# A change to a kernel

A Trainium2 kernel in Tile. Each change is traced through the code before it is run; then its result is given, and at the end why.

## The inputs

From the reference program:

~~~python
D_MODEL = 1024
BATCH = 1
SEQ = 512
DEPTH = 1
N_META = 16
HEAD_DIM = 64
N_Q_HEADS = D_MODEL // HEAD_DIM
N_KV_HEADS = N_Q_HEADS // 4
Q_PER_KV = N_Q_HEADS // N_KV_HEADS
WINDOW = 128
BLOCK = 128
ATTN_WIDTH = N_Q_HEADS * HEAD_DIM
KV_WIDTH = N_KV_HEADS * HEAD_DIM
SSM_GROUP = 16
SSM_WIDTH = D_MODEL // 2
SSM_GROUPS = SSM_WIDTH // SSM_GROUP
SSM_STATE = 64
D_FF = ((8 * D_MODEL // 3 + 255) // 256) * 256
NORM_EPS = 1e-6
NEG_INF = -1e30
SPLITS = [ATTN_WIDTH, ATTN_WIDTH + KV_WIDTH, ATTN_WIDTH + 2 * KV_WIDTH,
          ATTN_WIDTH + 2 * KV_WIDTH + SSM_WIDTH,
          ATTN_WIDTH + 2 * KV_WIDTH + SSM_WIDTH + D_MODEL]
IN_WIDTH = SPLITS[-1] + D_MODEL
DEPTH_2 = 2
CHUNK = 64
Q_BLOCK = 128
PLE_DIM = 256
MLA_HEADS = 16
MLA_Q_LORA = D_MODEL // 2
MLA_KV_LORA = D_MODEL // 4
MLA_NOPE = 128
MLA_ROPE = 64
MLA_V = 128
ROPE_THETA = 10000.0
GLA_HEADS = 4
GLA_QK = D_MODEL // 2
GLA_VD = D_MODEL
GLA_DK = GLA_QK // GLA_HEADS
GLA_DV = GLA_VD // GLA_HEADS
def setup_inputs(seed=0):
    out = dict(first_inputs(seed))
    for name, value in second_inputs(seed + 1).items():
        if name != "x":
            out[name + "_2"] = value
    return out
def setup_inputs(seed=0):
    import zlib
    import numpy as np
    out = dict(_drawn_inputs(seed))
    spreads = {}
    factors = {'ffn1_norm': 7.078,
     'mix_norm': 8.0,
     'attn_sinks': 8.0,
     'ssm_a_re': 64.0,
     'ssm_a_im': 3.994,
     'ssm_log_step': 4.087,
     'ssm_b_re': 5.618,
     'ssm_b_im': 5.635,
     'ssm_c_re': 5.594,
     'ssm_c_im': 5.57,
     'ffn2_norm': 8.0,
     'final_norm': 3.138,
     'mla_q_norm_2': 8.0,
     'mla_kv_norm_2': 8.0,
     'mla_w_uq_2': 3.306,
     'mla_w_uk_2': 3.645,
     'gla_b_a_2': 6.144,
     'gla_o_norm_2': 40.145,
     'ln1_g_2': 4.588,
     'ln1_b_2': 4.424,
     'ln2_g_2': 4.331,
     'ln2_b_2': 4.477,
     'ffn_conv_b_2': 8.0,
     'ple_b_gate_2': 64.0}
    for name, (base, spread) in spreads.items():
        noise = np.random.default_rng([zlib.crc32(name.encode()), seed]).standard_normal(out[name].shape)
        drawn = base * np.exp(spread * noise) if base else spread * noise
        out[name] = __import__('jax').numpy.asarray(drawn.astype(out[name].dtype))
    for name, factor in factors.items():
        out[name] = (out[name] * factor).astype(out[name].dtype)
    return out
~~~

## The kernel

This version passes the check below. Parts that the changes do not touch are left out, as marked.

~~~python
import math
from contextlib import ExitStack
import numpy as np
import concourse.bacc as bacc
import concourse.bass as bass
import concourse.tile as tile
from concourse import bass_utils, mybir
F32 = mybir.dt.float32
F32R = mybir.dt.float32r
I32 = mybir.dt.int32
AF = mybir.ActivationFunctionType
ALU = mybir.AluOpType
AX = mybir.AxisListType
PSUM = bass.MemoryType.PSUM
DRAM = bass.MemoryType.DRAM
P = 128
D = 1024
KD = D // P
S = 512
NM = 16
T1 = S + NM
DFF = 2816
SEGS = (2, 4, 4, 4, 4, 4)
NEG = -1e30
class Vecs:
    def __init__(self):
        self.col = {}
        self.n = 0
    def add(self, name, n):
        self.col[name] = self.n
        self.n += n
VEC = Vecs()
for _n, _c in (("ffn1_norm", 8), ("mix_norm", 8), ("ffn2_norm", 8), ("final_norm", 8),
               ("mla_q_norm", 4), ("mla_kv_norm", 2), ("ln1_g", 16), ("ln1_b", 16), ("ln2_g", 16), ("ln2_b", 16),
# ... lines 35 to 38 left out
def build(nc, tc, A, out):
    with ExitStack() as es:
        body(nc, tc, A, out, es)
def body(nc, tc, A, out, es):
    cp = es.enter_context(tc.tile_pool(name="cp", bufs=1))
    wp = es.enter_context(tc.tile_pool(name="wp", bufs=2))
    sm = es.enter_context(tc.tile_pool(name="sm", bufs=2))
    zp = es.enter_context(tc.tile_pool(name="zp", bufs=1))
    psp = {}
    dr = es.enter_context(tc.tile_pool(name="dr", bufs=1, space=DRAM))
    V, SC, GP, PE = nc.vector, nc.scalar, nc.gpsimd, nc.tensor
    def tt(o, a, b, op, e=None):
        return (e or V).tensor_tensor(o, a, b, op=op)
    def mul(o, a, b, e=None):
        return tt(o, a, b, ALU.mult, e)
    def add(o, a, b, e=None):
        return tt(o, a, b, ALU.add, e)
    def sub(o, a, b, e=None):
        return tt(o, a, b, ALU.subtract, e)
    def ts(o, a, s1, s2=None, op0=ALU.mult, op1=ALU.add, e=None):
        if s2 is None:
            return (e or V).tensor_scalar(o, a, s1, None, op0=op0)
        return (e or V).tensor_scalar(o, a, s1, s2, op0=op0, op1=op1)
    def stt(o, a, s, b, op0, op1):
        return V.scalar_tensor_tensor(o, a, s, b, op0=op0, op1=op1)
    def act(o, a, f, **kw):
        return SC.activation(o, a, f, **kw)
    def chain(op, prev):
        if prev is None:
            return op()
        with tc.issue_after(prev.ins):
            return op()
    def psm():
        return psp["pool"].tile([P, 2, 512], F32, tag="mm", name="mm", bufs=3)
    def pss(tag="b"):
        tag = tag if tag in psp["tags"] else "b" if "b" in psp["tags"] else "s"
        return psp["pool"].tile([P, 512], F32, tag=tag, name="ps_" + tag, bufs=psp["tags"][tag])
    def banks(**tags):
        if psp:
            psp["cm"].__exit__(None, None, None)
        psp["cm"] = tc.tile_pool(name=f"ps{len(woff)}", bufs=1, space=PSUM)
        psp["pool"] = psp["cm"].__enter__()
        psp["tags"] = tags
# ... lines 82 to 102 stand in the diff
        raw = wp.tile([P, 1024], F32, tag="raw", name="raw", bufs=2)
        nc.sync.dma_start(raw[:, :n], A[name][off:off + P * n].rearrange("(p n) -> p n", p=P))
        hi = wp.tile([P, 1024], F32R, tag="whi", name="whi", bufs=5)
        lo = wp.tile([P, 1024], F32R, tag="wlo", name="wlo", bufs=5)
        chain(lambda: act(hi[:, :n], raw[:, :n], AF.Copy), hold.get("act"))
        chain(lambda: sub(lo[:, :n], raw[:, :n], hi[:, :n].bitcast(F32)), hold.get("dve"))
        ready.setdefault(name, []).append((hi, lo))
    def wload(name, n):
        if not ready.get(name):
            fetch(name, n)
        return ready[name].pop(0)
    C528 = ((0, 264), (264, 528))
    C512 = ((16, 528),)
    CS = ((0, 512),)
    def mm3(o, w, c, m0, x, cols, m=P):
        kt = len(x)
        for k in range(kt):
            a = k * c + m0
# ... lines 121 to 128 stand in the diff
        return o[:m]
    def nat(ws, c, m0, n, x, t0, m):
        o = pss()
        kt = len(x)
        kw_ = kt // len(ws)
        for k in range(kt):
            w, kk_ = ws[k // kw_], k % kw_
            for i, (a, b) in enumerate(((0, 0), (1, 0), (0, 1))):
                PE.matmul(o[:m, :n], x[k][a][:, t0:t0 + m], w[b][:, kk_ * c + m0:kk_ * c + m0 + n],
                          start=(k == 0 and i == 0), stop=(k == kt - 1 and i == 2))
        return o[:m, :n]
    def v2(t):
        return t.rearrange("p (a n) -> p a n", a=2)
    def rsqrt(v, shape, scale, eps):
        x = sm.tile([P, 8], F32, name="rs_x")[:, :shape]
        y = sm.tile([P, 8], F32, name="rs_y")[:, :shape]
        t = sm.tile([P, 8], F32, name="rs_t")[:, :shape]
        u = sm.tile([P, 8], F32, name="rs_u")[:, :shape]
        if scale is None:
            x = v
        else:
            ts(x, v, scale, eps)
        ts(y.bitcast(I32), x.bitcast(I32), -0.5, float(0x5F3759DF))
        mul(t, y, y)
        mul(t, t, x)
        ts(u, t, 0.375, -1.25)
        mul(u, u, t)
        stt(y, u, 1.875, y, ALU.add, ALU.mult)
        mul(t, y, y)
        mul(t, t, x)
        ts(u, t, -0.5, 1.5)
        mul(y, y, u)
        return y
    def split_scaled(src, g, k, n):
        zh = zp.tile([P, n], F32R, name=f"zh{k}")
        zl = zp.tile([P, n], F32R, name=f"zl{k}")
        act(zh, src, AF.Copy, scale=g)
        stt(zl, src, g, zh.bitcast(F32), ALU.mult, ALU.subtract)
        return zh, zl
    def sumsq(tiles):
        acc = zp.tile([P, T1], F32, name="acc")
        n = tiles[0].shape[1]
        for k, t in enumerate(tiles):
            if k == 0:
                act(acc[:, :n], t, AF.Square)
            else:
                sq = zp.tile([P, T1], F32, name="sq", bufs=2)
                act(sq[:, :n], t, AF.Square)
                add(acc[:, :n], acc[:, :n], sq[:, :n], None if k == len(tiles) - 1 else GP)
        return acc[:, :n]
# ... lines 179 to 185 stand in the diff
        m0 = n - S
        pst = pss("s")
        if m0:
            V.memset(pst[:, 4:5], 1.0)
            PE.matmul(pst[:m0, 4:5], acc[:, :m0], ones)
        for j in range(4):
            PE.matmul(pst[:, j:j + 1], acc[:, m0 + j * P:m0 + (j + 1) * P], ones)
        r = rsqrt(pst[:, :5 if m0 else 4], 5 if m0 else 4, scale, eps)
        if R is None:
            R = zp.tile([P, T1], F32, name="R")
        act(R[:, m0:n], bcast(r), AF.Copy)
        if m0:
            pb = pss("s")
            PE.transpose(pb[:, :m0], r[:m0, 4:5].to_broadcast([m0, P]), ident[:m0, :m0])
            act(R[:, :m0], pb[:, :m0], AF.Copy)
        return r, R[:, :n]
    def rms_operand(src, gname, scale, eps):
        z = [split_scaled(t, vcol(gname, k), k, t.shape[1]) for k, t in enumerate(src)]
        acc = sumsq(src)
        r, R = token_rsqrt(acc, scale, eps)
        return z, r, R
    def swiglu(ph, z, R, cols, n, w1n, w3n, w2n, hs, hook=None):
        na = len(cols)
        w = n // na
        v = lambda t: t.rearrange("p (a n) -> p a n", a=na)
        mc = tuple((c0 - cols[0][0], c1 - cols[0][0]) for c0, c1 in cols)
        def down(mids):
            seg = len(mids)
            nt = 8 // seg
            for c in range(8 // nt):
                w2 = wload(w2n, 1024)
                for mo in range(nt):
                    k = c * nt + mo
                    p2 = proj(w2, nt * P, mo * P, mids, mc)[:, :na, :w]
                    stt(v(hs[k]), p2, 0.5, v(hs[k]), ALU.mult, ALU.add)
        pend = None
        for si, seg in enumerate(SEGS):
            mids = []
            for _ in range(seg):
                p1 = proj(wload(w1n, 1024), P, 0, z, cols)[:, :na, :w]
# ... lines 226 to 235 left out
                last = sub(ml, b, mh.bitcast(F32))
# ... lines 237 to 256 left out
    def sincos(pool, x, sh, tag):
        hp = math.pi / 2
        c1 = 1.5703125
# ... lines 260 to 263 left out
        ts(k, k, MAGIC, op0=ALU.subtract)
# ... lines 265 to 273 left out
        ts(cs, cs, 1.0, op0=ALU.add)
        ts(u, k, 0.25, MAGIC)
        ts(u, u, MAGIC, op0=ALU.subtract)
# ... lines 277 to 296 left out
        ts(k, k, MAGIC, op0=ALU.subtract)
# ... lines 298 to 302 left out
        ts(o, o, 1.0, op0=ALU.add)
        ts(k, k, 127.0, op0=ALU.add)
        V.tensor_copy(ki, k)
        ts(ki, ki, 23, op0=ALU.logical_shift_left)
        mul(o, o, ki.bitcast(F32))
        return o
    def cmul(orr, oi, ar, ai, br, bi, t0, t1, e=None):
# ... lines 310 to 315 left out
    def ssm_params(sp):
# ... lines 317 to 324 left out
        t0 = sp.tile(sh, F32, name="st0")
# ... lines 326 to 364 left out
        va = lambda t: t[:, :512].rearrange("p (a c) -> p a c", c=32)
# ... lines 366 to 377 left out
        for hf in range(2):
# ... lines 379 to 423 left out
            for q in range(2):
                bst = sp.tile([P, 4, 2, P], F32, name="bst")
                for hh in range(2):
                    pt = pss()
# ... lines 428 to 444 left out
    def ssm_quarter(q, sp):
# ... lines 446 to 451 left out
        M = sp.tile([P, 4, P], F32, name="M")
# ... lines 453 to 469 left out
        t0, t1, t2, t3 = (sp.tile(sh, F32, name=f"sq{i}") for i in range(4))
        for hf in range(2):
            pb = [pss(), pss()]
# ... lines 473 to 484 left out
        V.tensor_tensor_scan(fl(t1), fl(rho), fl(t0), 0.0, op0=ALU.mult, op1=ALU.add)
        V.tensor_tensor_scan(fl(t3), fl(rho), fl(t2), 0.0, op0=ALU.mult, op1=ALU.add)
# ... lines 487 to 491 left out
        add(t2, t2, t3, GP)
        py = pss()
        for a in range(4):
            o = py[:, a * P:(a + 1) * P]
            PE.matmul(o, M[:, a], U[:, a, 4:], start=True, stop=False)
            PE.matmul(o, G[:, 0, a * P:(a + 1) * P], t0[:, a, 3:131], start=False, stop=False)
            PE.matmul(o, G[:, 1, a * P:(a + 1) * P], t2[:, a, 3:131], start=False, stop=True)
        y0 = sp.tile([P, 512], F32, name="y0", tag="sq1")
        y1 = sp.tile([P, 512], F32, name="y1", tag="sq3")
        act(y0, py, AF.Square)
        ts(y0, y0, 0.044715, 1.0)
        mul(y0, y0, py)
        act(y0, y0, AF.Tanh, scale=math.sqrt(2 / math.pi))
        stt(y1, y0, 1.0, py, ALU.add, ALU.mult)
        yd = y_d[q * P:(q + 1) * P].rearrange("(a e c) (j m) -> e j c a m", a=4, e=2, j=4)
        for e in range(2):
            for j in range(4):
# ... lines 509 to 514 stand in the diff
        swiglu(ph, z, R, C528, T1, "ffn1_w1", "ffn1_w3", "ffn1_w2", h, lambda: next(par, None))
        fetch("w_in", 1024)
    def dump(tiles, n):
        od = out.rearrange("(k p t) -> k p t", p=P, t=n)
        for k, t in enumerate(tiles):
            nc.sync.dma_start(od[k], t)
    z, r, R = rms_operand(h, "mix_norm", 1.0 / D, 1e-6)
    hr = [t[:, NM:] for t in h]
    Rr = R[:, NM:]
    mask = cp.tile([P, 272 + 144], F32, name="mask")
    nc.sync.dma_start(mask, A["mask"])
    sink = cp.tile([P, 16], F32, name="sink")
    nc.sync.dma_start(sink, A["sinks"])
    with tc.tile_pool(name="m1", bufs=1) as mp:
        att = mp.tile([P, 8, S], F32, name="att")
        with tc.tile_pool(name="m2", bufs=1) as ap_:
# ... lines 531 to 553 left out
            for j in range(5):
                c0, m = (0, NM) if j == 0 else (NM + (j - 1) * P, P)
# ... lines 556 to 581 left out
            def scores1(u):
                pp, n = u
                W = 144 if n == 0 else 272
# ... lines 585 to 587 left out
                sc = [ap_.tile([P, 4, 272], F32, name="sc", bufs=3) for _ in range(2)]
                st = [[sm.tile([P, 4], F32, name=f"at{j}{s_}", bufs=2) for j in range(3)] for s_ in range(2)]
                for i in range(4):
                    pq = [pss("q"), pss("q")]
# ... lines 592 to 614 left out
            def turn1(u):
                pp, n = u
                W = 144 if n == 0 else 272
                sc, mt = live.pop(u)
# ... lines 619 to 624 left out
                for s_ in range(2):
                    pT = ap_.tile([P, 2, 512], F32, name="pT", bufs=2)
                    for j in range(1 if n == 0 else 0, 2):
                        pt = pss("t")
                        c0 = W - P if j else NM
# ... lines 630 to 637 left out
            def values1(u):
                pp, n = u
# ... lines 640 to 657 left out
                    gate(zp.tile([P, T1], F32, name="acc" if ui == 5 else "sq", bufs=1 if ui == 5 else 2)[:, :S])
# ... lines 659 to 664 left out
        with tc.tile_pool(name="m3", bufs=2) as gp_:
# ... lines 666 to 677 left out
            for i in range(8):
# ... lines 679 to 681 left out
                stt(ga, ga, 1.0, att[:, i], ALU.add, ALU.mult)
                wg = wload("glu", 1024)
                qa = proj(wg, 256, 0, yo, CS)
                qb = proj(wg, 256, P, yo, CS)
                gb = gp_.tile([P, S], F32, name="gb")
                act(gb, qb[:, 0], AF.Tanh, scale=0.5)
                stt(gb, gb, 1.0, qa[:, 0], ALU.add, ALU.mult)
                stt(gs, gs, 1.0, gb, ALU.add, ALU.mult)
                stt(ga, gs, 0.5, ga, ALU.mult, ALU.add)
                gh = gp_.tile([P, S], F32R, name=f"gh{i}", bufs=1)
                gl = gp_.tile([P, S], F32R, name=f"gl{i}", bufs=1)
                act(gh, ga, AF.Copy)
                sub(gl, ga, gh.bitcast(F32))
                mg.append((gh, gl))
            for k in range(8):
                p = proj(wload("w_out", 1024), P, 0, mg, CS)
                stt(hr[k], p[:, 0], 0.5, hr[k], ALU.mult, ALU.add)
            fetch("ffn2_w1", 1024)
            fetch("ffn2_w3", 1024)
    rpc = tc.tile_pool(name="rp", bufs=1)
    rp = rpc.__enter__()
    cosT = rp.tile([P, S], F32, name="cosT")
    sinT = rp.tile([P, S], F32, name="sinT")
    mmask = rp.tile([P, 4, S], F32, name="mmask")
    def rope_tables(tp):
        yield
        pi = tp.tile([P, S + 4], I32, name="pi")
        nc.sync.dma_start(pi, A["pos"])
        pf = tp.tile([P, S], F32, name="pf")
        V.tensor_copy(pf, pi[:, :S])
        ts(pf, pf, vcol("inv_freq", 0))
        sn, cs = sincos(tp, pf, [P, S], "rt")
        V.tensor_copy(cosT, cs)
        ts(sinT, sn, vcol("rope_sign", 0))
        ts(pi, pi, 6, op0=ALU.arith_shift_right)
        pc = tp.tile([P, S + 4], F32, name="pc")
        V.tensor_copy(pc, pi)
        for b in range(4):
            ts(mmask[:, b], pc[:, :S], pc[:, S + b:S + b + 1], NEG, ALU.is_gt, ALU.mult)
    z, _, R = rms_operand(hr, "ffn2_norm", 1.0 / D, 1e-6)
    with tc.tile_pool(name="rt", bufs=1) as tp, tc.tile_pool(name="f2", bufs=2) as ph:
        rope = rope_tables(tp)
        swiglu(ph, z, R, CS, S, "ffn2_w1", "ffn2_w3", "ffn2_w2", hr, lambda: next(rope, None))
    fetch("mla_in", 1024)
    fetch("mla_in", 1024)
    z, _, R = rms_operand(hr, "final_norm", 1.0 / D, 1e-6)
    for k in range(KD):
# ... lines 729 to 736 stand in the diff
            self.aq = zp.tile([P, T1], F32, name="acc")[:, :S]
            self.ad = pool.tile([P, S], F32, name="ad", bufs=1)
        def put(self, k, m):
            x = self.xs[k]
            if k == 0:
                stt(x, x, self.a, m, ALU.mult, ALU.add)
                pc = pss("s")
# ... lines 744 to 791 stand in the diff
        zl = zp.tile([P, S], F32R, name=f"zl{k}")
        act(zh, x, AF.Copy)
        sub(zl, x, zh.bitcast(F32))
        return zh, zl
    def conv_ffn(li, xs, a, mixer):
        with tc.tile_pool(name=f"cf{li}", bufs=2) as ph:
            pt, pp = [], []
            for k in range(2):
                t = ph.tile([P, S], F32, name="pt", tag="pg")
                nc.sync.dma_start(t, A["pT"].rearrange("(l k p t) -> l k p t", l=2, p=P, t=S)[li, k])
                th = ph.tile([P, S], F32R, name=f"pth{k}", bufs=1)
                tl = ph.tile([P, S], F32R, name=f"ptl{k}", bufs=1)
# ... lines 804 to 822 stand in the diff
            z = close(norm, "ln1", "w_up")
            norm = Norm(ph, xs, 1.0)
            def up(j):
                ts_ = []
                for half in range(2):
                    c = li * 132 + half * NF + j
                    p = proj(wload("w_up", 1024), P, 0, z, CS)[:, 0]
                    t = ph.tile([P, S], F32, name=f"cv{half}")
                    act(t, p, AF.Identity, scale=vcol("conv_w", c + 88), bias=vcol("conv_b", li * 44 + half * NF + j))
                    stt(t[:, 1:], p[:, :S - 1], vcol("conv_w", c + 44), t[:, 1:], ALU.mult, ALU.add)
                    stt(t[:, 2:], p[:, :S - 2], vcol("conv_w", c), t[:, 2:], ALU.mult, ALU.add)
                    ts_.append(t)
                u, g = ts_
                act(g, g, AF.Gelu_apprx_tanh)
                mul(u, u, g, GP if j < NF - 1 else None)
                mh = ph.tile([P, S], F32R, name="mh", bufs=9)
                ml = ph.tile([P, S], F32R, name="ml", bufs=9)
# ... lines 840 to 856 left out
            for si, seg in enumerate(SEGS):
                mids = []
                for _ in range(seg):
                    mids.append(up(j))
# ... lines 861 to 864 left out
                hold.clear()
            down(si, pend)
            hb = sm.tile([P, 8], F32, name="hb")
            ts(hb, vec[:, VEC.col["ple_b"] + li * 8:VEC.col["ple_b"] + li * 8 + 8], 0.5)
            z = close(norm, "ln2", "ple_g")
            for k in range(8):
                p = proj(wload("ple_g", 1024), P, 0, z, CS)[:, 0]
                t = ph.tile([P, S], F32, name="pg")
                act(t, p, AF.Tanh, scale=0.5, bias=hb[:, k:k + 1])
                stt(t, t, 1.0, pp[k], ALU.add, ALU.mult)
# ... lines 875 to 888 stand in the diff
            mul(o, x, cosT)
            for i in range(4):
                a, b = slice(32 * i, 32 * i + 32), slice(32 * (i ^ 1), 32 * (i ^ 1) + 32)
                mul(t[a], x[b], sinT[b])
            add(o, o, t)
        rotate(k1, k2, kr)
        kh = mp.tile([P, S], F32R, name="kh", bufs=1)
        kl = mp.tile([P, S], F32R, name="kl", bufs=1)
        act(kh, k1, AF.Copy)
        sub(kl, k1, kh.bitcast(F32))
        def operand(tiles, gname, scale, pre):
            o = []
            for k, t in enumerate(tiles):
                th = mp.tile([P, S], F32R, name=f"{pre}h{k}", bufs=1)
                tl = mp.tile([P, S], F32R, name=f"{pre}l{k}", bufs=1)
                g = vcol(gname, k)
                act(th, t, AF.Copy, scale=g)
                stt(tl, t, g, th.bitcast(F32), ALU.mult, ALU.subtract)
                o.append((th, tl))
            acc = sumsq(tiles)
            Rk = mp.tile([P, S], F32, name=pre + "R", bufs=1)
            r, _ = token_rsqrt(acc, scale, 1e-5, Rk)
# ... lines 911 to 918 stand in the diff
        pair = {}
        def project(pr_):
            d = pair[pr_] = {}
            w = wload("w_uq", 1024)
            d["q"] = []
            for e in range(2):
                t = mp.tile([P, S], F32, name="qn", bufs=4)
                mul(t, proj(w, 256, e * P, oq, CS)[:, 0], Rq)
                d["q"].append(t)
                yield
            p = proj(wload("w_uq", 512), P, 0, oq, CS)[:, 0]
            qr = mp.tile([P, S], F32, name="qr", bufs=1)
            q2 = mp.tile([P, S], F32, name="q2", bufs=1)
            rotate(qr, q2, p)
            d["r"] = []
            for e in range(2):
                t = mp.tile([P, S], F32R, name=f"qr{e}")
                a, b = slice(64 * e, 64 * e + 64), slice(64 - 64 * e, 128 - 64 * e)
                act(t[a], qr[a], AF.Copy)
                sub(t[b], qr[a], t[a].bitcast(F32))
                d["r"].append(t)
            yield
            w = wload("w_ukv", 1024)
            d["k"] = []
            for e in range(2):
                t = mp.tile([P, S], F32, name="kn", bufs=4)
                mul(t, proj(w, 512, e * P, okv, CS)[:, 0], Rkv)
                d["k"].append(t)
                yield
            vt = d["v"] = mp.tile([P, 4, 256], F32, name="vt")
            for b in range(4):
                p = nat([w], 512, 256, 256, okv, b * P, P)
                act(vt[:, b], p, AF.Copy, scale=rkv[:, b:b + 1])
                yield
        og = {}
        def output(gi, put=None):
            for c in range(4):
                w = wload("mla_o", 1024)
                for mo in range(2):
                    k = c * 2 + mo
                    p = proj(w, 256, mo * P, [og[gi * 4 + i] for i in range(4)], CS)[:, 0]
                    if put:
                        put(k, p)
                    elif gi == 0:
                        stt(hr[k], hr[k], RT2, p, ALU.mult, ALU.add)
                    else:
                        add(hr[k], hr[k], p)
                    yield
        live = {}
        def scores(u):
# ... lines 969 to 977 left out
            sc = mp.tile([P, S], F32, name="sc", bufs=4)
# ... lines 979 to 985 left out
        def turn(u):
            hd_, b = u
            N = (b + 1) * P
            sc = live[u]
            pt = pss("t")
# ... lines 991 to 995 left out
        def values(u):
            hd_, b = u
            e, vt = hd_ % 2, pair[hd_ // 2]["v"]
            if b == 0:
                live[hd_] = pss("o")
            po, pT = live[hd_], live.pop(u)
            for kt in range(b + 1):
                PE.matmul(po[:, b * P:(b + 1) * P], vt[:, kt, e * P:(e + 1) * P], pT[:, kt * P:(kt + 1) * P],
                          start=(kt == 0), stop=(kt == b))
            if b == 3:
                oh = zp.tile([P, S], F32R, name=f"zh{hd_ % 8}")
                ol = zp.tile([P, S], F32R, name=f"zl{hd_ % 8}")
                act(oh, po, AF.Copy)
                sub(ol, po, oh.bitcast(F32))
                og[hd_] = (oh, ol)
        def take(gens, n):
            while n > 0 and gens:
                try:
                    next(gens[0])
                    n -= 1
                except StopIteration:
                    gens.pop(0)
        take([project(0)], 99)
        banks(b=2, q=2, t=2, o=1, s=1)
        units = [(hd_, b) for hd_ in range(16) for b in range(4)]
        nu = len(units)
        pq, oq_ = [], []
        for i in range(nu + 2):
            if i < nu:
                if i % 8 == 0 and i // 8 + 1 < 8:
                    take(pq, 99)
                    pq.append(project(i // 8 + 1))
                scores(units[i])
            take(pq, 1)
            if 1 <= i <= nu:
                turn(units[i - 1])
            if i % 8 == 4:
                take(pq, 1)
            if i % 2 == 1:
                take(oq_, 1)
            if i >= 2:
                values(units[i - 2])
                if (i - 1) % 16 == 0 and i < nu:
                    oq_.append(output((i - 2) // 16))
        take(oq_, 99)
        banks(b=6, s=2)
    rpc.__exit__(None, None, None)
    conv_ffn(0, hr, 1.0, lambda put: take([output(3, put)], 99))
    z = [split(x, k) for k, x in enumerate(hr)]
    with tc.tile_pool(name="g1", bufs=2) as mp:
        gc = mp.tile([P, 2 * P + 8], F32, name="gc", bufs=1)
        nc.sync.dma_start(gc[:, :P + 2], A["gla_c"])
        on = mp.tile([P, D], F32, name="on", bufs=1)
        nc.sync.dma_start(on, A["gla_on"])
        wa2 = mp.tile([17, 512], F32, name="wa2", bufs=1)
        nc.sync.dma_start(wa2, A["gla_a2"])
        p = proj(wload("gla_a", 128), 16, 0, z, CS, m=16)[:, 0]
        aT = mp.tile([17, S], F32, name="aT", bufs=1)
        V.memset(aT, 1.0)
        act(aT[:16], p, AF.Copy)
        L = [mp.tile([P, 2, S], F32, name="L", tag="rg", bufs=4) for _ in range(2)]
        lm = [mp.tile([P, 2, S], F32, name="lm", tag="rg", bufs=4) for _ in range(2)]
        half = lambda t, b: t[b // 2][:, b % 2]
        for b in range(4):
            p = pss("s")
            PE.matmul(p, aT[:, b * P:(b + 1) * P], wa2)
            act(half(L, b), p, AF.Abs)
            ts(half(lm, b), p, 0.0, op0=ALU.min)
# ... lines 1064 to 1075 left out
        pd = pss("s")
# ... lines 1077 to 1090 left out
        vt = mp.tile([P, 4, D], F32, name="gv", bufs=1)
# ... lines 1092 to 1105 left out
        def recur(hh):
            hc = slice(hh * P, (hh + 1) * P)
            prev = None
            po[hh] = []
            for b in range(4):
# ... lines 1111 to 1116 left out
                for c in range(2):
                    n = 2 * b + c
                    s_ = mp.tile([P, 256], F32, name="S", bufs=6)
# ... lines 1120 to 1123 left out
                    prev = s_
# ... lines 1125 to 1175 left out
def chunked(w, kt, c):
    K, M = w.shape
    return np.ascontiguousarray(w.reshape(kt, P, M // c, c).transpose(2, 1, 0, 3)).reshape(-1)
# ... lines 1179 to 1184 left out
def arrays(I):
    f = {k: np.asarray(v) for k, v in I.items()}
    arr = {}
# ... lines 1188 to 1212 left out
    prev = np.where(kj > qi, 0, NEG).astype(np.float32)
# ... lines 1214 to 1216 left out
    ga_ = lambda x: x.reshape(16, 2, 64).transpose(1, 2, 0).reshape(P, 16)
    def blk(x):
        o = np.zeros((2, 64, 16, 2, 16), np.float32)
        x = x.reshape(16, 2, 64, 16)
        for e in range(2):
            o[e, :, :, e] = x[:, e].transpose(1, 0, 2)
        return o.reshape(P, 512)
    ls = np.broadcast_to(f["ssm_log_step"][0][:, None], (32, 64))
    arr["ssm"] = np.concatenate([ga_(f["ssm_a_re"][0]), ga_(f["ssm_a_im"][0]), ga_(ls), blk(f["ssm_b_re"][0]), blk(f["ssm_b_im"][0]),
                                 blk(f["ssm_c_re"][0].transpose(0, 2, 1)), blk(f["ssm_c_im"][0].transpose(0, 2, 1))], 1)
    dm = np.zeros((2, 16, 16, 2, 16), np.float32)
    d = f["ssm_d"][0].reshape(16, 2, 16)
    for e in range(2):
        for c in range(16):
            dm[e, c, :, e, c] = d[:, e, c]
    arr["ssm_dm"] = dm.reshape(32, 512)
    pos = f["positions_2"][0]
# ... lines 1234 to 1240 stand in the diff
    arr["w_uq"] = np.concatenate([chunked(t[:, i], 4, t.shape[2]) for i in range(8) for t in (nope, rope)])
    wk, wv = (f["mla_w_%s_2" % n][0].reshape(256, 8, 256) for n in ("uk", "uv"))
    arr["w_ukv"] = chunked(np.concatenate([wk, wv], 2).reshape(256, 4096), 2, 512)
    arr["mla_o"] = segchunk(f["mla_w_o_2"][0], (4, 4, 4, 4))
    w = f["gla_w_in_2"][0]
    kvr = [segchunk(w[:, c:c + 256], (4, 4)) for c in (*range(1024, 2048, 256), *range(512, 1024, 256), *range(2048, 3072, 256))]
    arr["gla_in"] = np.concatenate([chunked(w[:, :512], 8, P)] + kvr)
    arr["gla_a"] = chunked(w[:, 3072:], 8, 16)
    arr["gla_o"] = chunked(f["gla_w_o_2"][0], 8, P)
    arr["gla_a2"] = np.concatenate([f["gla_w_a2_2"][0], f["gla_b_a_2"]], 0)
    arr["gla_on"] = np.broadcast_to(f["gla_o_norm_2"][0], (P, D))
# ... lines 1252 to 1255 left out
    arr["gla_c"] = np.concatenate([tri, ind], 1)
    wu = f["ffn_w_up_2"].reshape(2, D, 2, 22, P).transpose(0, 1, 3, 2, 4).reshape(2, D, 5632)
    arr["w_up"] = np.concatenate([chunked(wu[i], 8, P) for i in range(2)])
    arr["w_down"] = np.concatenate([segchunk(f["ffn_w_down_2"][i], SEGS) for i in range(2)])
    arr["ple_g"] = np.concatenate([chunked(f["ple_w_gate_2"][i], 8, P) for i in range(2)])
    arr["ple_p"] = np.concatenate([chunked(f["ple_w_proj_2"][i], 2, 512) for i in range(2)])
    arr["pT"] = f["p_2"][:, 0].transpose(0, 2, 1).reshape(-1)
    return {k: np.ascontiguousarray(v) for k, v in arr.items()}
def kernel(**inputs):
    nc = bacc.Bacc("TRN2", target_bir_lowering=False, num_devices=1)
    arr = arrays(inputs)
    A = {n: nc.dram_tensor(f"in_{n}_dram", a.shape, mybir.dt.from_np(a.dtype), kind="ExternalInput").ap() for n, a in arr.items()}
    o = nc.dram_tensor("out_0_dram", (D * S,), F32, kind="ExternalOutput").ap()
    with tile.TileContext(nc, schedule_with_timeline_sim=True) as tc:
        build(nc, tc, A, o)
    r = bass_utils.run_bass_kernel_spmd(nc, [{f"in_{n}_dram": a for n, a in arr.items()}], core_ids=[0])
    return np.ascontiguousarray(np.asarray(r.results[0]["out_0_dram"]).reshape(D, S).T)[None]
~~~

## The check

Each version is built for the chip and then run in the instruction-level simulator with its race detector on. The run must end, and the outputs must be finite and agree with the reference within bounds. A version can fail by a data race, a semaphore race, a deadlock, NaN or inf, wrong values, a read of memory that it has not written, or a refusal by the build. The simulator fills memory that was never written with NaN and refuses most reads of bytes that still belong to an earlier tile. Tile gives a tile its slot at its first write; tiles of one tag take their slots in the order in which the code first writes them, while other ready work may be reordered; a deadlock over slots is found when the kernel is built. The race detector takes semaphore waits and drains, with what follows from them, as order. Queue order serves between TensorE's matmuls and transposes, except in the row-tile case below; on another engine it does not order a compute instruction's write after an earlier compute instruction's read, whatever the distance. It also counts as data races, when nothing orders them, two engines on one PSUM bank and 32-partition quadrant, reads included; two matmuls from different row tiles of one tiling mode into one bank and quadrant; and two Pool instructions in which different Q7 cores both read or both write the same 16 partitions, the cores being counted from each operand's start partition. A wait on an engine's compute instruction covers its earlier compute instructions. Most reads of SBUF or PSUM bytes last written under another tensor's name are refused, padding included.

## Change 1, to the kernel above

~~~diff
--- before.py
+++ after.py
@@ -82,21 +82,21 @@
     woff = {}
     vec = cp.tile([P, VEC.n], F32, name="vec")
     nc.sync.dma_start(vec, A["vec"])
-    h = []
-    hd = A["hT"].rearrange("(k p t) -> k p t", p=P, t=T1)
-    for k in range(KD):
-        t = cp.tile([P, T1], F32, name=f"h{k}")
-        nc.sync.dma_start(t, hd[k])
-        h.append(t)
+    h = [cp.tile([P, T1], F32, name=f"h{k}") for k in range(KD)]
     ident = cp.tile([P, P], F32, name="ident")
-    nc.sync.dma_start(ident, A["ident"])
     ones = cp.tile([P, 1], F32, name="ones")
     V.memset(ones, 1.0)
+    onesd = cp.tile([P, 1], F32, name="onesd")
+    act(onesd, ones, AF.Copy, scale=1.0 / D)
     def vcol(name, k):
         c = VEC.col[name] + k
         return vec[:, c:c + 1]
     ready = {}
     hold = {}
+    last = {}
+    def behind(op):
+        with tc.issue_after(last["pe"].ins):
+            return op()
     def fetch(name, n):
         off = woff.get(name, 0)
         woff[name] = off + P * n
@@ -121,8 +121,8 @@
             wh, wl = w[0][:, a:a + m], w[1][:, a:a + m]
             for j, (lhs, r) in enumerate(((wh, 0), (wh, 1), (wl, 0))):
                 for i, (c0, c1) in enumerate(cols):
-                    PE.matmul(o[:, i, :c1 - c0], lhs, x[k][r][:, c0:c1],
-                              start=(k == 0 and j == 0), stop=(k == kt - 1 and j == 2))
+                    last["pe"] = PE.matmul(o[:, i, :c1 - c0], lhs, x[k][r][:, c0:c1],
+                                           start=(k == 0 and j == 0), stop=(k == kt - 1 and j == 2))
     def proj(w, c, m0, x, cols, m=P):
         o = psm() if len(cols) == 2 else pss().unsqueeze(1)
         mm3(o[:m], w, c, m0, x, cols, m)
@@ -179,7 +179,7 @@
     def bcast(r):
         pb = pss("s")
         for j in range(4):
-            PE.transpose(pb[:, j * P:(j + 1) * P], r[:, j:j + 1].to_broadcast([P, P]), ident)
+            last["pe"] = PE.transpose(pb[:, j * P:(j + 1) * P], r[:, j:j + 1].to_broadcast([P, P]), ident)
         return pb
     def token_rsqrt(acc, scale, eps, R=None):
         n = acc.shape[1]
@@ -509,6 +509,12 @@
                 o = e * 64 + j * 16
                 nc.sync.dma_start(yd[e, j], y1[o:o + 16].rearrange("p (a m) -> p a m", a=4))
     banks(s=2)
+    hd = A["hT"].rearrange("(k p t) -> k p t", p=P, t=T1)
+    for k in range(KD):
+        nc.sync.dma_start(h[k], hd[k])
+        if k < 2:
+            fetch(("ffn1_w1", "ffn1_w3")[k], 1024)
+    nc.sync.dma_start(ident, A["ident"])
     z, _, R = rms_operand(h, "ffn1_norm", 1.0 / D, 1e-6)
     with tc.tile_pool(name="sp", bufs=1) as sp, tc.tile_pool(name="f1", bufs=2) as ph:
         par = ssm_params(sp)
@@ -729,8 +735,6 @@
         stt(hr[k], hr[k], vcol("final_norm", k), R, ALU.mult, ALU.mult)
     oness = cp.tile([P, P], F32, name="oness")
     V.memset(oness, 1.0 / P)
-    onesd = cp.tile([P, 1], F32, name="onesd")
-    V.memset(onesd, 1.0 / D)
     class Norm:
         def __init__(self, pool, xs, a):
             self.p, self.xs, self.a = pool, xs, a
@@ -744,48 +748,59 @@
                 PE.matmul(pc, oness, x)
                 c = self.p.tile([P, S], F32, name="lc", bufs=1)
                 act(c, pc, AF.Copy)
-                for t in self.xs[1:]:
-                    stt(t, t, self.a, c, ALU.mult, ALU.subtract)
                 sub(x, x, c)
+                for i, t in enumerate(self.xs[1:]):
+                    if self.a == 1.0 and i > 0:
+                        sub(t, t, c, GP)
+                    else:
+                        stt(t, t, self.a, c, ALU.mult, ALU.subtract)
                 act(self.aq, x, AF.Square)
                 return
             add(x, x, m)
             sq = zp.tile([P, T1], F32, name="sq", bufs=2)[:, :S]
             act(sq, x, AF.Square)
             add(self.ad, self.ad if k > 1 else self.xs[0], x)
-            add(self.aq, self.aq, sq, None if k > KD - 3 else GP)
-        def stats(self):
-            pd, pq = pss(), pss("s")
-            for p, t in ((pd, self.ad), (pq, self.aq)):
+            add(self.aq, self.aq, sq, GP if k < 5 else None)
+        def sums(self):
+            self.d, self.q = pss(), pss("s")
+            for p, t in ((self.d, self.ad), (self.q, self.aq)):
                 for j in range(4):
-                    PE.matmul(p[:, j:j + 1], t[:, j * P:(j + 1) * P], onesd)
+                    last["pe"] = PE.matmul(p[:, j:j + 1], t[:, j * P:(j + 1) * P], onesd)
+        def factors(self):
             va = sm.tile([P, 4], F32, name="ln_va")
             mu = sm.tile([P, 4], F32, name="ln_mu")
-            act(va, pd[:, 0:4], AF.Square)
-            stt(va, pq[:, 0:4], 1e-5, va, ALU.add, ALU.subtract)
+            act(va, self.d[:, 0:4], AF.Square)
+            stt(va, self.q[:, 0:4], 1e-5, va, ALU.add, ALU.subtract)
             r = rsqrt(va, 4, None, None)
-            self.last = mul(mu, pd[:, 0:4], r)
+            self.last = mul(mu, self.d[:, 0:4], r)
+            return r, mu
+        def spread(self, r, mu):
             self.R, self.M = bcast(r), bcast(mu)
         def apply(self, g, b, li):
-            z = []
-            def low(k):
-                return sub(z[k][1], self.xs[k], z[k][0].bitcast(F32))
-            last = self.last
+            z, xs = [], self.xs
+            v = lambda k: (vcol(g, li * 8 + k), vcol(b, li * 8 + k))
+            def out(k, prev):
+                gk, bk = v(k)
+                if k % 2:
+                    act(xs[k], xs[k], AF.Identity, scale=gk, bias=bk)
+                else:
+                    prev = chain(lambda: ts(xs[k], xs[k], gk, bk), prev)
+                return chain(lambda: sub(z[k][1], xs[k], z[k][0].bitcast(F32)), prev)
+            prev = self.last
             with tc.high_priority():
-                for k, x in enumerate(self.xs):
+                for k, x in enumerate(xs):
                     zh = zp.tile([P, S], F32R, name=f"zh{k}")
                     zl = zp.tile([P, S], F32R, name=f"zl{k}")
                     z.append((zh, zl))
-                    gk, bk = vcol(g, li * 8 + k), vcol(b, li * 8 + k)
-                    last = chain(lambda: mul(x, x, self.R), last)
-                    last = chain(lambda: sub(x, x, self.M), last)
+                    prev = chain(lambda: mul(x, x, self.R), prev)
+                    prev = chain(lambda: sub(x, x, self.M), prev)
+                    gk, bk = v(k)
                     a = act(zh, x, AF.Identity, scale=gk, bias=bk)
                     if k > 0:
-                        last = chain(lambda: low(k - 1), last)
-                    last = chain(lambda: ts(x, x, gk, bk), last)
-                    if k == 1:
-                        hold["dve"], hold["act"] = last, a
-                chain(lambda: low(KD - 1), last)
+                        prev = out(k - 1, prev)
+                    if k == 3:
+                        hold["dve"], hold["act"] = prev, a
+                out(KD - 1, prev)
             return z
     def split(x, k):
         zh = zp.tile([P, S], F32R, name=f"zh{k}")
@@ -804,19 +819,22 @@
                 act(th, t, AF.Copy)
                 sub(tl, t, th.bitcast(F32))
                 pt.append((th, tl))
-            def embed():
+            def embed(w, mo):
+                p = proj(w, 512, mo * P, pt, CS)[:, 0]
+                t = ph.tile([P, S], F32, name=f"pp{len(pp)}", bufs=1)
+                act(t, p, AF.Copy, scale=0.5)
+                pp.append(t)
+            def close(norm, name, nxt):
                 w = wload("ple_p", 1024)
-                for mo in range(4):
-                    p = proj(w, 512, mo * P, pt, CS)[:, 0]
-                    t = ph.tile([P, S], F32, name=f"pp{len(pp)}", bufs=1)
-                    act(t, p, AF.Copy, scale=0.5)
-                    pp.append(t)
-            def close(norm, name, nxt):
-                fetch("ple_p", 1024)
                 for _ in range(3):
                     fetch(nxt, 1024)
-                norm.stats()
-                embed()
+                embed(w, 0)
+                behind(norm.sums)
+                behind(lambda: embed(w, 1))
+                r, mu = norm.factors()
+                behind(lambda: embed(w, 2))
+                behind(lambda: norm.spread(r, mu))
+                behind(lambda: embed(w, 3))
                 return norm.apply(name + "_g", name + "_b", li)
             norm = Norm(ph, xs, a)
             mixer(norm.put)
@@ -875,14 +893,13 @@
                 add(xs[k], xs[k], t)
             hold.clear()
     with tc.tile_pool(name="a2", bufs=2) as mp:
+        kr = mp.tile([P, S], F32, name="kr", tag="sc", bufs=4)
+        mul(kr, proj(wload("mla_in", 1024), P, 0, z, CS)[:, 0], R)
         cq, ckv = [], []
         for i in range(6):
-            t = mp.tile([P, S], F32, name="cq", tag="qn" if i < 4 else "kn", bufs=4)
+            t = mp.tile([P, S], F32, name="cq", tag="kn" if i < 2 else "qn", bufs=4)
             mul(t, proj(wload("mla_in", 1024), P, 0, z, CS)[:, 0], R)
-            (cq if i < 4 else ckv).append(t)
-        p = proj(wload("mla_in", 1024), P, 0, z, CS)[:, 0]
-        kr = mp.tile([P, S], F32, name="kr", tag="sc", bufs=4)
-        mul(kr, p, R)
+            (ckv if i < 2 else cq).append(t)
         k1 = mp.tile([P, S], F32, name="k1", tag="sc", bufs=4)
         k2 = mp.tile([P, S], F32, name="k2", tag="sc", bufs=4)
         def rotate(o, t, x):
@@ -911,8 +928,8 @@
             rk = mp.tile([P, 4], F32, name=pre + "r", bufs=1)
             V.tensor_copy(rk, r)
             return o, rk, Rk
+        okv, rkv, Rkv = operand(ckv, "mla_kv_norm", 1.0 / 256, "ov")
         oq, _, Rq = operand(cq, "mla_q_norm", 1.0 / 512, "oq")
-        okv, rkv, Rkv = operand(ckv, "mla_kv_norm", 1.0 / 256, "ov")
         mul(cosT, cosT, Rq)
         mul(sinT, sinT, Rq)
         scale = 192.0 ** -0.5
@@ -1234,7 +1251,7 @@
     arr["pos"] = np.concatenate([np.broadcast_to(pos, (P, S)), pos.reshape(4, P).T], 1)
     w = f["mla_w_in_2"][0]
     x1, x2 = w[:, 768:800], w[:, 800:832]
-    arr["mla_in"] = chunked(np.concatenate([w[:, :768], x1, x2, x1, x2], 1), 8, P)
+    arr["mla_in"] = chunked(np.concatenate([x1, x2, x1, x2, w[:, 512:768], w[:, :512]], 1), 8, P)
     w = f["mla_w_uq_2"][0].reshape(512, 8, 2, 192)
     rope = w[..., 128:].reshape(512, 8, P)
     nope = w[..., :128].reshape(512, 8, 256)
~~~

### Trace

1. The hunks, in order.
   - a: `h` tiles are created without their DMA, the `ident` DMA moves, `onesd` is written by ScalarE, and `last` and `behind` are new.
   - b, c: `mm3` and `bcast` record `last["pe"]`.
   - d: the `h` and `ident` DMAs stand after `banks(s=2)`, with two early fetches (tags `raw`, `whi`, `wlo`).
   - e: the old `onesd` memset goes.
   - f: `Norm.put` moves some subtractions to Pool; `stats` splits into `sums`, `factors` and `spread`; `apply` is reordered, and odd k is rescaled on ScalarE.
   - g: `embed` works one block at a time, and `close` interleaves (PSUM tags `b`, `s`).
   - h, i, j: the `mla_in` columns, projection order, tags `kn`/`qn`/`sc` and operand order change.

2. Hunk a, `onesd`. `V.memset(ones, 1.0)` precedes `act(onesd, ones, AF.Copy, scale=1.0 / D)`. The operand is [128,1] fp32 in SBUF, legal on ScalarE. The value is 1 × 2^-10, exact. Its readers in `sums` come far later under the same tile, and the removed memset leaves no second writer.

3. Hunks a and d, `h` and `ident`. Does anything read them before their DMA? What is printed between the old place and the new is tiles, dictionaries and constants, the writes of `ones` and `onesd`, function definitions and `banks(s=2)`, none of which reads `h` or `ident`. `bcast`, `token_rsqrt` and the ssm functions use `ident` only when called, and the first call is `rms_operand(h, "ffn1_norm", ...)`, traced after `nc.sync.dma_start(ident, A["ident"])`. All eight DMAs `nc.sync.dma_start(h[k], hd[k])` run before it too. Each tile keeps its own name `h{k}`, so the slots are distinct. Closed.

4. Hunk d, fetches. At k=0 `fetch("ffn1_w1", 1024)` takes whi/wlo slot 0, at k=1 `ffn1_w3` takes slot 1; `raw` has two slots. `hold` is empty, so `chain` runs the op plainly. In `swiglu`, `wload(w1n, 1024)` finds a ready pair and pops it; `woff` has advanced by 131072, so the next fetch reads the second chunk. Two of five slots are held before the first matmul, in the order of use. The line that pops `w3` is left out, but `ready` is keyed by name. `banks` names its pool from `len(woff)`; the call stands before the fetches, so the first name is unchanged, and later calls come after both names exist either way. Closed.

5. Hunks b and c, the name `last`. `swiglu` has `last = sub(ml, b, mh.bitcast(F32))`, which binds a local of `swiglu`. Does that hide the dictionary from `mm3`? No: `mm3`, `bcast`, `behind` and `Norm.sums` are separate functions or methods whose free name resolves to the scope of `body`, and they only assign an item or, in `behind`, read it. A rebinding of `last` directly in `body`, in the left-out GLA lines, would break it; none is printed. `behind` needs `.ins` on a matmul or a transpose result, the same attribute that `chain` takes from Vector and Scalar results.

6. Hunk f, `put`. For k=0 and a=1.0: `sub(x, x, c)` on VectorE, xs[1] by `stt` on VectorE, and xs[2..7] by `sub(t, t, c, GP)`. `c` is `self.p.tile([P, S], F32, name="lc", bufs=1)`, an SBUF copy of `pc`, so Pool touches no PSUM, which the Trainium skill forbids it. Every Pool operand starts at partition 0 and spans 128, so each core keeps to its own 16 partitions. t·1 − c equals t − c. Could `add(x, x, m)` at k=2 run before Pool's subtraction? Both name the same tile, so Tile places a wait. With any other a, all seven take `stt`, as before.

7. `add(self.aq, self.aq, sq, GP if k < 5 else None)`: k=1..4 on Pool, 5..7 on VectorE. The aq dependency passes from Pool to VectorE at k=5 through one tile. `sq` has two slots, each freed by its add. No fault.

8. Hunks f and g, PSUM slots in `close`, under `banks(b=6, s=2)`. embed 0 takes a `b` slot, `sums` takes `b` for d and `s` for q, and embeds 1 and 2 take `b`. `spread` takes the other `s` for R, then q's slot for M. Is q free by then? Its last reader is `stt(va, self.q[:, 0:4], ...)`, which comes before r exists, and the transposes read r. embed 3 takes a fifth `b`. At most five `b` slots are needed even if none were evacuated.

9. Could the new PE edges form a cycle? The PE order is embed 0, sums, embed 1, embed 2, spread, embed 3. Each edge goes to an earlier traced instruction. `spread` waits for VectorE's `factors`, which wait on `sums`, before it in the queue. Embeds 1 and 2 need only `w`, `pt` and free banks; their `act(t, p, AF.Copy, scale=0.5)` on ScalarE needs nothing later. No cycle.

10. Weight slots in `close`: `wload("ple_p", 1024)` fetches first, then three of `nxt`, so four of five slots, in the former order. `w` is freed after embed 3, which depends on nothing that needs a fifth slot. `pp{len(pp)}` runs 0..3 in ln1 and 4..7 in ln2, matching `pp[k]` for k in 0..7.

11. `self.d` is read by `act(va, ...)` on ScalarE and then by `mul(mu, self.d[:, 0:4], r)` on VectorE. Do two engines meet in the bank? r descends from va, so the second read follows the first. R and M sit in different `s` banks, both read by VectorE only.

12. `apply`, first trips. k=0: mul, sub, then zh0 = act(x0·g+b). k=1: mul and sub on x1, zh1, then `out(0)`: `ts(xs[0], ...)` in place, then zl0 = x0 − zh0. k=2: mul, sub, zh2, then `out(1)`: `act(xs[1], xs[1], AF.Identity, scale=gk, bias=bk)`, then zl1 on VectorE. Last: `out(7)` after the loop. Each zl reads the rescaled x, and each x is rescaled once, after its zh was made.

13. Is the odd-k in-place ScalarE write ordered after the earlier ScalarE read `act(zh, x, ...)`? Queue order would not serve, but both accesses are of one tile and Tile tracks write-after-read and emits the wait. For even k the write is on VectorE and the read on ScalarE, the same kind of dependency. Operands: scale and bias are [128,1] fp32 columns of `vec`, already legal for zh. Values: the Trainium skill gives the affine one rounding, and any small difference between zh and x goes into zl.

14. Does the `hold` change block anything? At k=3, `prev` is the zl2 subtraction and `a` is zh3's act. Later fetches of `w_up` are queued behind both; neither needs a weight fetched after them, since three chunks are already in hand and `apply` uses none. `out(2, prev)` has an even k, so `chain` gets a VectorE instruction; for odd k its last op is VectorE's subtraction as well.

15. Hunks h and j. The array is x1,x2,x1,x2 (4 × 32 = 128), 512:768 (256), then 0:512: 896 columns, seven chunks of 128. The kernel takes chunk 0 for `kr`, chunks 1 and 2 for `ckv` and 3..6 for `cq`. The two prefetched chunks are popped first, in order. The `zl`, `zh` and `R` that they read remain those of `final_norm`.

16. Tags: `kr`, `k1`, `k2` use three of four `sc` slots; `ckv` two of four `kn`; `cq` four of four `qn`. `qn` is wanted again in `project(0)`, after `operand(cq, ...)` has read those tiles. `rotate(k1, k2, kr)` still follows `kr`'s write.

17. Hunk i: the two `operand` calls swap. `acc` has one slot; the first call's users end before the second needs it. `rkv` is copied out by `V.tensor_copy(rk, r)`, so reuse of `rs_y` does no harm. `Rq` exists before `mul(cosT, cosT, Rq)`. Closed.

18. Weighing. The steps found no fault. The riskiest new access is the in-place `act(xs[k], xs[k], AF.Identity, ...)` between zh's read and zl's read; it is closed by all three naming one tile and by `return chain(lambda: sub(z[k][1], xs[k], ...), prev)` being traced after it. What remains is the left-out code and the result types that `behind` needs. The forecast is a pass.

Verdict before the run: it passes the check (chance of passing: 88 in 100).

### Result

The version passed the check.

## Why change 1 passed

A near version read memory that it had not written, or went out of bounds:

~~~text
RuntimeError: Attempt to read data for sbuf tensor oqR_10543 (id: 1157) accessed memory that's potentially conflicting with
  - mh_9496 (line 236, 
~~~

From that version to this one (the hunks that bear on the fault; 10 others are left out):

~~~diff
--- before.py
+++ after.py
@@ -191,20 +190,18 @@
             PE.matmul(pst[:m0, 4:5], acc[:, :m0], ones)
         for j in range(4):
-            last["pe"] = PE.matmul(pst[:, j:j + 1], acc[:, m0 + j * P:m0 + (j + 1) * P], ones)
-        return pst[:, :5 if m0 else 4]
-    def spread_rsqrt(r, R):
-        m0 = R.shape[1] - S
-        act(R[:, m0:], bcast(r), AF.Copy)
+            PE.matmul(pst[:, j:j + 1], acc[:, m0 + j * P:m0 + (j + 1) * P], ones)
+        r = rsqrt(pst[:, :5 if m0 else 4], 5 if m0 else 4, scale, eps)
+        if R is None:
+            R = zp.tile([P, T1], F32, name="R")
+        act(R[:, m0:n], bcast(r), AF.Copy)
         if m0:
             pb = pss("s")
             PE.transpose(pb[:, :m0], r[:m0, 4:5].to_broadcast([m0, P]), ident[:m0, :m0])
             act(R[:, :m0], pb[:, :m0], AF.Copy)
+        return r, R[:, :n]
     def rms_operand(src, gname, scale, eps):
         z = [split_scaled(t, vcol(gname, k), k, t.shape[1]) for k, t in enumerate(src)]
         acc = sumsq(src)
-        pst = token_sums(acc)
-        r = rsqrt(pst, pst.shape[1], scale, eps)
-        R = zp.tile([P, T1], F32, name="R")[:, :acc.shape[1]]
-        spread_rsqrt(r, R)
+        r, R = token_rsqrt(acc, scale, eps)
         return z, r, R
     def swiglu(ph, z, R, cols, n, w1n, w3n, w2n, hs, hook=None):
@@ -938,36 +923,18 @@
                 stt(tl, t, g, th.bitcast(F32), ALU.mult, ALU.subtract)
                 o.append((th, tl))
-            return o
-        def inverse(pst, scale, pre):
-            r = mp.tile([P, 4], F32, name=pre + "r", bufs=1)
-            V.tensor_copy(r, rsqrt(pst, 4, scale, 1e-5))
-            return r
-        Rkv = mp.tile([P, S], F32, name="ovR", bufs=1)
-        Rq = mp.tile([P, S], F32, name="oqR", bufs=1)
-        okv = operand(ckv, "mla_kv_norm", "ov")
-        acc = sumsq(ckv)
-        pst = behind(lambda: token_sums(acc))
-        behind(lambda: latent(cq, "qn"))
-        rkv = inverse(pst, 1.0 / 256, "ov")
-        behind(lambda: spread_rsqrt(rkv, Rkv))
-        behind(lambda: latent(cq, "qn"))
-        oq = operand(cq, "mla_q_norm", "oq")
-        accq = sumsq(cq)
+            acc = sumsq(tiles)
+            Rk = mp.tile([P, S], F32, name=pre + "R", bufs=1)
+            r, _ = token_rsqrt(acc, scale, 1e-5, Rk)
+            rk = mp.tile([P, 4], F32, name=pre + "r", bufs=1)
+            V.tensor_copy(rk, r)
+            return o, rk, Rk
+        okv, rkv, Rkv = operand(ckv, "mla_kv_norm", 1.0 / 256, "ov")
+        oq, _, Rq = operand(cq, "mla_q_norm", 1.0 / 512, "oq")
+        mul(cosT, cosT, Rq)
+        mul(sinT, sinT, Rq)
         scale = 192.0 ** -0.5
         pair = {}
         def project(pr_):
             d = pair[pr_] = {}
-            w = wload("w_ukv", 1024)
-            d["k"] = []
-            for e in range(2):
-                t = mp.tile([P, S], F32, name="kn", bufs=4)
-                mul(t, proj(w, 512, e * P, okv, CS)[:, 0], Rkv)
-                d["k"].append(t)
-                yield
-            vt = d["v"] = mp.tile([P, 4, 256], F32, name="vt")
-            for b in range(4):
-                p = nat([w], 512, 256, 256, okv, b * P, P)
-                act(vt[:, b], p, AF.Copy, scale=rkv[:, b:b + 1])
-                yield
             w = wload("w_uq", 1024)
             d["q"] = []
@@ -989,4 +956,16 @@
                 d["r"].append(t)
             yield
+            w = wload("w_ukv", 1024)
+            d["k"] = []
+            for e in range(2):
+                t = mp.tile([P, S], F32, name="kn", bufs=4)
+                mul(t, proj(w, 512, e * P, okv, CS)[:, 0], Rkv)
+                d["k"].append(t)
+                yield
+            vt = d["v"] = mp.tile([P, 4, 256], F32, name="vt")
+            for b in range(4):
+                p = nat([w], 512, 256, 256, okv, b * P, P)
+                act(vt[:, b], p, AF.Copy, scale=rkv[:, b:b + 1])
+                yield
         og = {}
         def output(gi, put=None):
@@ -1054,13 +1033,5 @@
                 except StopIteration:
                     gens.pop(0)
-        first = [project(0)]
-        behind(lambda: take(first, 4))
-        pst = behind(lambda: token_sums(accq))
-        rq = inverse(pst, 1.0 / 512, "oq")
-        behind(lambda: take(first, 3))
-        behind(lambda: spread_rsqrt(rq, Rq))
-        mul(cosT, cosT, Rq)
-        mul(sinT, sinT, Rq)
-        take(first, 99)
+        take([project(0)], 99)
         banks(b=2, q=2, t=2, o=1, s=1)
         units = [(hd_, b) for hd_ in range(16) for b in range(4)]
~~~

In the passing kernel `Rq` is written before its readers. `oq, _, Rq = operand(cq, ...)` calls `token_rsqrt(acc, scale, 1e-5, Rk)`, and there `act(R[:, m0:n], bcast(r), AF.Copy)` fills all 512 columns, since n = 512 and m0 = 0. Only then come `mul(cosT, cosT, Rq)` and `take([project(0)], 99)`, whose query projections are multiplied by `Rq`. Change 1 moves this `operand` call behind the `ckv` one, but keeps it ahead of every reader.

The near version shows what that prevents. Its `project` began with `w_ukv`: two yields for k and four for v. `take(first, 4)` and then `take(first, 3)` advance it seven steps, so the seventh is the first query projection, `mul(t, proj(w, 256, e * P, oq, CS)[:, 0], Rq)`. `spread_rsqrt(rq, Rq)` was traced after that. The read of `oqR` therefore met bytes last written as `mh`. The message names both tiles; that this multiply is the reader is likely, from the count. The rule, refusal to read bytes that still belong to an earlier tile, comes from the check and the message. Tile orders a read after a write already traced and cannot supply a later one.

The normalisation changes also hold: each rescaled `xs[k]` comes after its `zh` and before its `zl`, on one tile.

On a chip. No chip run of this version is shown, and a pass in the simulator leaves that open.

The trace in hindsight. The forecast was right. Step 17 decided the place that the near version broke, but briefly: "`Rq` exists before `mul(cosT, cosT, Rq)`" does not name the write in `token_rsqrt` or the first reader in `project(0)`; the code supports it. Steps 8 to 14 closed the new normalisation order: at most five `b` slots of six, and `zl2` as the value held at k=3.



The pass settles, for the simulator, the doubts left open in steps 4, 5 and 18: the left-out line that takes `ffn1_w3`, a possible rebinding of `last`, and the `.ins` of matmul and transpose results. Those three rested on left-out lines or on unseen result types.

To carry over. When a generator's work is reordered and advanced by counted steps, count its yields and check that every tile read by the last step taken has its write traced earlier; semaphores generated from traced accesses do not repair a read traced before the write.
